# A change to a kernel

A Trainium2 kernel in raw Bass. Each change is traced through the code before it is run; then its result is given, and at the end why.

## The inputs

From the reference program:

~~~python
D_MODEL = 1024
BATCH = 1
SEQ = 512
DEPTH = 1
N_MIXERS = 2
EPS = 1e-6
DSW_PATTERNS = ((128, 1), (512, 4), (2048, 16))
DSW_GROUPS = len(DSW_PATTERNS)
DSW_HEADS = 16
DSW_HEAD_DIM = D_MODEL // DSW_HEADS
DSW_IN_DIM = 3 * DSW_GROUPS * DSW_HEADS * DSW_HEAD_DIM
GLA_HEADS = 4
GLA_DK = D_MODEL // 2
GLA_DV = D_MODEL
GLA_HK = GLA_DK // GLA_HEADS
GLA_HV = GLA_DV // GLA_HEADS
GLA_GATE_RANK = 16
GLA_TAU = 16.0
GLA_CHUNK = 64
GLA_SPLITS = (GLA_DK, 2 * GLA_DK, 2 * GLA_DK + GLA_DV, 2 * GLA_DK + GLA_DV + GLA_GATE_RANK)
GLA_IN_DIM = 2 * GLA_DK + 2 * GLA_DV + GLA_GATE_RANK
FFN_DIM = 2816
CONV_WIDTH = 3
N_ATTN_LAYERS = (DEPTH + 1) // N_MIXERS
N_GLA_LAYERS = DEPTH // N_MIXERS
kernel_name = "hybrid_dilated_attn_gla_convffn_adaln"
_drawn_inputs = setup_inputs
def setup_inputs(seed: int = 0) -> dict:
    key = jax.random.key(seed)
    ks = jax.random.split(key, 20)
    D, F = D_MODEL, FFN_DIM
    def nrm(k, shape, scale):
        return jax.random.normal(k, shape, jnp.float32) * scale
    return {
        "x": nrm(ks[0], (BATCH, SEQ, D), 1.0),
        "c": nrm(ks[1], (BATCH, D), 1.0),
        "w_ada": nrm(ks[2], (DEPTH, D, 6 * D), 0.5 * D ** -0.5),
        "b_ada": nrm(ks[3], (DEPTH, 6 * D), 0.01),
        "norm_mix": 1.0 + nrm(ks[4], (DEPTH, D), 0.01),
        "norm_ffn": 1.0 + nrm(ks[5], (DEPTH, D), 0.01),
        "attn_w_in": nrm(ks[6], (N_ATTN_LAYERS, D, DSW_IN_DIM), D ** -0.5),
        "attn_w_out": nrm(ks[7], (N_ATTN_LAYERS, D, D), D ** -0.5),
        "gla_w_in": nrm(ks[8], (N_GLA_LAYERS, D, GLA_IN_DIM), D ** -0.5),
        "gla_w_gate": nrm(ks[9], (N_GLA_LAYERS, GLA_GATE_RANK, GLA_DK), GLA_GATE_RANK ** -0.5),
        "gla_b_gate": nrm(ks[10], (N_GLA_LAYERS, GLA_DK), 0.01),
        "gla_norm": 1.0 + nrm(ks[11], (N_GLA_LAYERS, GLA_HV), 0.01),
        "gla_w_out": nrm(ks[12], (N_GLA_LAYERS, GLA_DV, D), GLA_DV ** -0.5),
        "ffn_w_up": nrm(ks[13], (DEPTH, D, 2 * F), D ** -0.5),
        "ffn_conv_w": nrm(ks[14], (DEPTH, CONV_WIDTH, F), CONV_WIDTH ** -0.5),
        "ffn_conv_b": nrm(ks[15], (DEPTH, F), 0.01),
        "ffn_w_down": nrm(ks[16], (DEPTH, F, D), F ** -0.5),
        "norm_final": 1.0 + nrm(ks[17], (D,), 0.01),
    }
def setup_inputs(seed=0):
    import zlib
    import numpy as np
    out = dict(_drawn_inputs(seed))
    spreads = {}
    factors = {'b_ada': 6.331, 'norm_mix': 8.0, 'norm_ffn': 8.0, 'ffn_conv_b': 8.0, 'norm_final': 5.746}
    for name, (base, spread) in spreads.items():
        noise = np.random.default_rng([zlib.crc32(name.encode()), seed]).standard_normal(out[name].shape)
        drawn = base * np.exp(spread * noise) if base else spread * noise
        out[name] = __import__('jax').numpy.asarray(drawn.astype(out[name].dtype))
    for name, factor in factors.items():
        out[name] = (out[name] * factor).astype(out[name].dtype)
    return out
~~~

## The kernel

This version passes the check below. Parts that the changes do not touch are left out, as marked.

~~~python
from contextlib import ExitStack
import concourse.bass as bass
from concourse import mybir
F32 = mybir.dt.float32
F32R = mybir.dt.float32r
ACT = mybir.ActivationFunctionType
ALU = mybir.AluOpType
AX = mybir.AxisListType
P = 128
T = 512
D = 1024
KT = D // P
NT = T // P
# ... lines 14 to 18 left out
HALF = T // 2
QUAD = 32
EPS = 1e-6
SCORE_SCALE = float(E) ** -0.5
MASKED = -3.0e38
ROOT_STEPS = 6
# ... lines 25 to 32 left out
MOD = 6 * KT
MIDDLE = (2, 6)
MOD1 = 2 * KT
ADA1 = ((0, 2), (2, 4), (4, 6), (6, 8))
# ... lines 37 to 49 left out
def decoder_layer(nc, x, c, w_ada, b_ada, norm_mix, norm_ffn, attn_w_in, attn_w_out,
# ... lines 51 to 60 left out
    with ctx:
        def tensor(scope, name, shape, dt=F32):
            return scope.enter_context(nc.sbuf_tensor(name, shape, dt))
        def sem(name):
            return ctx.enter_context(nc.semaphore(name))
        xT = tensor(ctx, "xT", [P, KT, T])
# ... lines 67 to 71 left out
        mask = tensor(ctx, "mask", [P, 2, HALF])
# ... lines 73 to 75 left out
        mod = tensor(ctx, "mod", [P, MOD])
        gain = tensor(ctx, "gain", [P, 2, KT])
# ... lines 78 to 91 left out
        probs = tensor(scope_a, "probs", [P, 2, 2, NT, HALF])
# ... lines 93 to 98 left out
        hh = tensor(scope_a, "hh", [P, KT, T], F32R)
        hl = tensor(scope_a, "hl", [P, KT, T], F32R)
        scope_a.close()
        scope_s = ExitStack()
        ada1 = tensor(scope_s, "ada1", [P, 2, KT, D // 2])
        acc1 = tensor(scope_s, "acc1", [P, MOD1 * P])
        x_nat = tensor(scope_s, "x_nat", [P, NT, D])
        xr_nat = tensor(scope_s, "xr_nat", [P, NT, D])
        xr = tensor(scope_s, "xr", [P, KT, T])
# ... lines 108 to 120 stand in the diff
        act_h = tensor(scope_f, "act_h", [P, FT, T], F32R)
        act_l = tensor(scope_f, "act_l", [P, FT, T], F32R)
        gate_in = tensor(scope_f, "gate_in", [P, T])
# ... lines 124 to 130 stand in the diff
        scope_e = ExitStack()
        out_n = tensor(scope_e, "out_n", [P, NT, D])
        nfin = tensor(scope_e, "nfin", [P, D])
        scope_e.close()
        banks = [ctx.enter_context(nc.psum_tensor(f"bank{i}", [P, T], F32)) for i in range(8)]
        proj, score, turn, o_acc = banks[0:2], banks[2:4], banks[4:6], banks[6:8]
# ... lines 137 to 143 stand in the diff
        cond_step, mod_step = sem("cond_step"), sem("mod_step")
        acc1_step, weighted, pool_acc1_step = sem("acc1_step"), sem("weighted"), sem("pool_acc1_step")
        start_turned = sem("start_turned")
        start_taken = sem("start_taken")
# ... lines 148 to 153 stand in the diff
        hh_done, hl_done = sem("hh_done"), sem("hl_done")
        mod1_done, mod1_taken = sem("mod1_done"), sem("mod1_taken")
        same_done = sem("same_done")
        h_ready, l_ready = sem("h_ready"), sem("l_ready")
        strip_done, strip_taken = sem("strip_done"), sem("strip_taken")
        tail_done = sem("tail_done")
        acc_step = sem("acc_step")
        y_done = sem("y_done")
        turned = [sem("turned0"), sem("turned1")]
        turn_taken = [sem("turn_taken0"), sem("turn_taken1")]
        scored, masked, nmax_done, exp_done = sem("scored"), sem("masked"), sem("nmax_done"), sem("exp_done")
        swapped, mix_dve, mix_act = sem("swapped"), sem("mix_dve"), sem("mix_act")
        scaled, pv_done = sem("scaled"), sem("pv_done")
        oa_copied, o_summed, oh_done, ol_done = sem("oa_copied"), sem("o_summed"), sem("oh_done"), sem("ol_done")
        x1_done = sem("x1_done")
        scores_seen, strip_seen = sem("scores_seen"), sem("strip_seen")
        fraw_in = [sem(f"fraw_in{i}") for i in range(FRAW)]
        fh_ready, fl_ready, fstrip_done = sem("fh_ready"), sem("fl_ready"), sem("fstrip_done")
        tap2_done, tap1_done, tap0_done = sem("tap2_done"), sem("tap1_done"), sem("tap0_done")
        gate_done, gated, act_h_done, act_l_done = sem("gate_done"), sem("gated"), sem("act_h_done"), sem("act_l_done")
        x2_done, nat_done, ssq_done, rstd_step, out_done, root_o_done, stored = (
            sem("x2_done"), sem("nat_done"), sem("ssq_done"), sem("rstd_step"), sem("out_done"),
            sem("root_o_done"), sem("stored"))
        gained, out_a_done = sem("gained"), sem("out_a_done")
# ... lines 178 to 192 left out
        out_banks = banks[0:OUT_AHEAD]
        fill_steps = [(o, t) for o in range(OUT_AHEAD) for t in range(KT - 1)]
        X1_STEPS = ([(o, slice(0, T)) for o in range(OUT_AHEAD)] +
                    [(o, slice(HALF * hf, HALF * (hf + 1))) for hf in range(2) for o in range(OUT_AHEAD, OUT_STRIPS)])
        def start_bank(c):
            return banks[(5, 6, 7, 4)[c]]
# ... lines 199 to 204 stand in the diff
            return isinstance(n, int) and n == 0
        def is_last(n):
            return isinstance(n, int) and n == PAIRS - 1
        def qkv_bank(n, par, s):
            return banks[2] if is_first(n) and s == 2 else proj[(par + s) % 2]
# ... lines 210 to 213 left out
                return None
            if is_first(n) and h < 8:
                return h // 2 + 3 if h < 6 else None
            return h // 2 + 2
# ... lines 218 to 224 stand in the diff
            return slice(at, at + n) if isinstance(at, int) else bass.ds(at, n)
        def bodies(eng, body):
            body(0, 0, True, False)
            with eng.Fori(0, (PAIRS - 2) // 2) as m:
# ... lines 229 to 232 left out
        def p_blocks(j):
            tiles = (2 * (j % 2), 2 * (j % 2) + 1)
            return [(b, part) for b in tiles for part in range(2) if not (j == 0 and b == 0 and part == 0)]
        def tile_of(t, f):
            at = slice(f, f + 1) if isinstance(f, int) else bass.ds(f, 1)
# ... lines 238 to 276 left out
        def _(sp):
            sp.dma_start(cond[:, 0, :], c_cols).then_inc(c_in, 16)
            for i in range(NT):
                sp.dma_start(x_nat[:, i, :], x_rows[i]).then_inc(x_in[i], 16)
            ada1_src = ada[:, :, 0:MOD1 * P].rearrange("p t (g n) -> p t g n", g=2)
            def load_ada1(c):
# ... lines 283 to 293 stand in the diff
            load_ada1(0)
            load_first(0)
            load_first(1)
            load_ada1(1)
# ... lines 298 to 300 left out
            def load_strips(n, first):
                for s in range(RING if first else 0, STRIPS):
                    kind, g = strip_of(s)
                    at = {"q": 0, "k": 1, "v": 2}[kind] * GROUPS * D + g * D
                    src = w_qkv[:, :, columns(sp, at + P * n, P)]
                    ada_loads = (4, 7) if first else (2, 5)
                    if s in ada_loads:
                        half = ada_loads.index(s)
                        src_ada = ada[:, half * KT // 2:(half + 1) * KT // 2, columns(sp, MOD1 * P + T * n, T)]
                    sp.wait_ge(h_ready, STRIPS * n + s - RING + 1)
                    sp.wait_ge(l_ready, STRIPS * n + s - RING + 1)
                    if at == 0:
                        sp.sem_inc(strip_seen, 1)
                    sp.dma_start(raw[:, s % RING], src).then_inc(raw_in[s % RING], 16)
                    if s in ada_loads:
# ... lines 316 to 322 stand in the diff
                load_strips(n, False)
            for o in range(OUT_STRIPS):
                g = QKV_STRIPS + o
                sp.wait_ge(h_ready, g - RING + 1)
                sp.wait_ge(l_ready, g - RING + 1)
                sp.dma_start(raw[:, g % RING], w_o[:, :, P * o:P * (o + 1)]).then_inc(raw_in[g % RING], 16)
            def up_columns(f, u):
                return w_up[:, :, columns(sp, FF * u + P * f, P)]
            for j in range(FRAW):
                sp.wait_ge(h_ready, QKV_STRIPS + OUT_STRIPS - 1 + j)
                sp.wait_ge(l_ready, QKV_STRIPS + OUT_STRIPS - 1 + j)
                sp.dma_start(raw[:, j], up_columns(0, j)).then_inc(fraw_in[j], 16)
            with sp.Fori(1, FT) as f:
                for u in range(2):
                    src = up_columns(f, u)
                    sp.wait_ge(fh_ready, 2 * f + u - FRAW + 1)
                    sp.wait_ge(fl_ready, 2 * f + u - FRAW + 1)
                    sp.dma_start(raw[:, u], src).then_inc(fraw_in[u], 16)
            with sp.Fori(0, FT // 2) as m:
                for u in range(2):
                    j = UP_STRIPS + 2 * m + u
                    src = w_down[columns(sp, 2 * m + u, 1)].rearrange("a p n -> p (a n)")
                    sp.wait_ge(fh_ready, j - FRAW + 1)
                    sp.wait_ge(fl_ready, j - FRAW + 1)
                    sp.dma_start(raw[:, u].rearrange("p t n -> p (t n)"), src).then_inc(fraw_in[u], 16)
            sp.wait_ge(act_l_done, FT)
            sp.wait_ge(fstrip_done, UP_STRIPS)
            sp.dma_start(nfin[:], norm_final.partition_broadcast(P)).then_inc(nfin_in, 16)
            for i in range(NT):
                for m, done in ((i, out_a_done), (i + NT, out_done)):
                    sp.wait_ge(done, i + 1)
                    sp.dma_start(out_rows[i][:, T * (m // 4):T * (m // 4 + 1)], out_part(out_n, m)).then_inc(stored, 16)
            sp.wait_ge(stored, 16 * 2 * NT)
        @block.gpsimd
        def _(pool):
            nc.gpsimd.memset(ident[:], 0.0).then_inc(const_done, 1)
            nc.gpsimd.memset(ones[:], 1.0).then_inc(const_done, 1)
            nc.gpsimd.memset(mask[:], 0.0).then_inc(const_done, 1)
            nc.gpsimd.memset(same[:], 0.0).then_inc(const_done, 1)
            pool.wait_ge(const_done, 4)
            nc.gpsimd.affine_select(out=ident[:], in_=ident[:], compare_op=ALU.not_equal, fill=1.0, base=0,
                                    pattern=[[-1, P]], channel_multiplier=1).then_inc(const_done, 1)
            view = same[:].rearrange("p (a i) -> p a i", i=4)
            nc.gpsimd.affine_select(out=view, in_=view, compare_op=ALU.not_equal, fill=1.0, base=0,
                                    pattern=[[0, P // 4], [-1, 4]], channel_multiplier=1).then_inc(const_done, 1)
            pool.wait_ge(const_done, 6)
            for r in range(4):
                if r:
                    pool.wait_ge(const_done, 6 + 2 * r)
                part = mask[QUAD * r:QUAD * (r + 1), 0]
                nc.gpsimd.affine_select(out=part[:, 0:P], in_=part[:, 0:P], compare_op=ALU.is_ge, fill=MASKED,
                                        base=-r, pattern=[[1, P]], channel_multiplier=-4).then_inc(const_done, 1)
                nc.gpsimd.affine_select(out=part[:, P:HALF], in_=part[:, P:HALF], compare_op=ALU.is_ge, fill=MASKED,
                                        base=r, pattern=[[-1, P]], channel_multiplier=4).then_inc(const_done, 1)
            pool.wait_ge(const_done, 14)
            for g in range(2):
                part = mask[:, 1, P * g:P * (g + 1)]
                nc.gpsimd.affine_select(out=part, in_=part, compare_op=ALU.is_ge, fill=MASKED,
                                        base=0, pattern=[[-1, P]], channel_multiplier=1).then_inc(const_done, 1)
            pool.wait_ge(norm_step, ROOT_STEPS)
            for i in (2, 3):
                nc.gpsimd.tensor_scalar(xr_nat[:, i], x_nat[:, i], root[:, ROOT_STEPS, i:i + 1], 0.0, ALU.mult, ALU.add
                                        ).then_inc(pool_xr_done, 1)
            part = acc1[:, 2 * P * ADA1[1][0]:2 * P * ADA1[1][1]]
            for t in range(1, KT):
                pool.wait_ge(weighted, t + 1)
                if t >= 2:
                    pool.wait_ge(pool_acc1_step, t - 1)
# ... lines 391 to 404 stand in the diff
            for i in range(NT):
                pe.wait_ge(x_in[i], 16)
            for t in range(KT):
                if t >= 4:
                    pe.wait_ge(start_taken, t - 3)
                for i in range(NT):
                    last = nc.tensor.transpose(banks[t % 4][:, P * i:P * (i + 1)], x_nat[:, i, P * t:P * (t + 1)], ident[:])
                last.then_inc(start_turned, 1)
            pe.wait_ge(rows_in, 5 * 16)
            nc.tensor.transpose(banks[4][:, 0:ROWS_A], rows_a[:], ident[0:ROWS_A, 0:ROWS_A])
            nc.tensor.transpose(banks[4][:, P:P + ROWS_B], rows_b[:], ident[0:ROWS_B, 0:ROWS_B]).then_inc(start_turned, 1)
            nc.tensor.matmul(banks[7][:, 0:P], same[:], same[:], start=True, stop=True).then_inc(same_done, 1)
            pe.wait_ge(xr_done, 2)
            pe.wait_ge(pool_xr_done, 2)
            for t in range(KT):
                pe.wait_ge(start_taken, KT + 2 + t - 3 if t >= 4 else KT - 3 + t)
                for i in range(NT):
                    last = nc.tensor.transpose(banks[t % 4][:, P * i:P * (i + 1)], xr_nat[:, i, P * t:P * (t + 1)], ident[:])
                last.then_inc(start_turned, 1)
            def start_modulation(c):
                lo, hi = ADA1[c]
                if c == 1:
                    pe.wait_ge(pool_acc1_step, KT - 1)
                else:
                    pe.wait_ge(acc1_step, KT * max(c, 1))
                for i in range(2 * (hi - lo)):
                    at = P * (2 * lo + i)
                    last = nc.tensor.transpose(start_bank(c)[:, P * i:P * (i + 1)], acc1[:, at:at + P],
                                               ident[:])
                last.then_inc(mod1_done, 1)
            def start_strips(tiles):
                for s, t in [(s, t) for t in tiles for s in range(RING)]:
# ... lines 437 to 443 stand in the diff
                    nc.tensor.matmul(bank[:], wl[:, s, t], hh[:, t], start=(t == 0), stop=False)
                    nc.tensor.matmul(bank[:], wh[:, s, t], hh[:, t], start=False, stop=False)
# ... lines 446 to 454 stand in the diff
                    nc.tensor.matmul(bank[:], wh[:, slot, t], xh[:, t], start=False, stop=False)
                    last = nc.tensor.matmul(bank[:], wh[:, slot, t], xl[:, t], start=False, stop=(t == KT - 1))
                return last
            def make_scores(n, par, d):
# ... lines 459 to 461 left out
                side, tiles = d // 2, (2 * (d % 2), 2 * (d % 2) + 1)
                for b in tiles:
                    at = HALF * (b % 2)
                    if side == 0:
                        lo = P * max(b - 1, 0)
                        for hd in range(2):
                            e = slice(E * hd, E * (hd + 1))
                            last = nc.tensor.matmul(score[hd][:, at + (P if b == 0 else 0):at + HALF],
# ... lines 470 to 529 left out
            def sum_squares(hf):
                pe.wait_ge(sq_added, OUT_STRIPS - 1 + (OUT_STRIPS - OUT_AHEAD) * hf)
# ... lines 532 to 535 left out
            def spread_root(hf):
                pe.wait_ge(diag_done, 2 * (hf + 1))
# ... lines 538 to 584 left out
            for hf in range(2):
                tokens = slice(HALF * hf, HALF * (hf + 1))
                for o in range(OUT_AHEAD, OUT_STRIPS):
                    if hf == 0:
                        pe.wait_ge(l_ready, QKV_STRIPS + o + 1)
                    pe.wait_ge(x1_done, o - OUT_AHEAD + 1 if hf == 0 else o + 1)
                    out_tiles(o, range(KT), tokens).then_inc(tail_done, 1)
                    if hf == 1 and o == OUT_AHEAD:
                        sum_squares(0)
                    if hf == 1 and o == OUT_STRIPS - 2:
                        spread_root(0)
            pe.wait_ge(fl_ready, 2)
            for hf in range(2):
                tokens = slice(HALF * hf, HALF * (hf + 1))
                for t in range(KT):
                    if hf == 0 and t == 3:
# ... lines 601 to 607 stand in the diff
                        last = nc.tensor.matmul(banks[j][:, tokens], wh_first[:, j, t], fl[:, t, tokens],
                                                start=False, stop=(t == KT - 1))
                        if hf == 1 and t == KT - 1:
                            last.then_inc(fstrip_done, 1)
            def up(i):
                for w in range(2):
                    for u in range(2):
# ... lines 615 to 621 left out
                        bank, slot = banks[2 * w + u], 2 * w + u
# ... lines 623 to 666 left out
        def _(act):
# ... lines 668 to 673 left out
            nc.scalar.activation(cond[:, 1], cond[:, 0], ACT.Exp, scale=-1.0).then_inc(cond_step, 1)
# ... lines 675 to 678 left out
            act.wait_ge(const_done, 4)
# ... lines 680 to 684 left out
            for t in range(KT):
                act.wait_ge(start_turned, t + 1)
                nc.scalar.activation(xT[:, t], banks[t % 4][:], ACT.Copy).then_inc(start_taken, 1)
            act.wait_ge(start_turned, KT + 1)
            nc.scalar.activation(cols_a[:], banks[4][:, 0:ROWS_A], ACT.Copy).then_inc(start_taken, 1)
            nc.scalar.activation(cols_b[:], banks[4][:, P:P + ROWS_B], ACT.Copy).then_inc(start_taken, 1)
            for t in range(KT):
                act.wait_ge(start_turned, KT + 2 + t)
                nc.scalar.activation(xr[:, t], banks[t % 4][:], ACT.Copy).then_inc(start_taken, 1)
# ... lines 694 to 704 left out
            def weigh_ada1(t):
                act.wait_ge(ada1_in[4 + t // 2], 32)
                for k in (t, t + 1):
                    nc.scalar.activation(ada1_slice(1, k), ada1_slice(1, k), ACT.Copy, scale=cond[:, 4, k:k + 1]
                                         ).then_inc(weighted, 1)
            def start_high(c):
                act.wait_ge(mod_step, 2 * (c + 1))
                for t in range(*ADA1[c]):
# ... lines 713 to 728 stand in the diff
                act.wait_ge(turned[1], turns_before(n) + use + 1)
                nc.scalar.activation(dst, turn[1][:], ACT.Copy).then_inc(turn_taken[1], 1)
            def body(n, par, project, attend):
                before = 2 if project else 0
                for h in range(HALVES):
# ... lines 734 to 749 left out
                    if attend:
                        if h in SCORE_AT:
# ... lines 752 to 754 left out
                            for b in (2 * (d % 2), 2 * (d % 2) + 1):
                                for hd in range(2):
                                    tile = probs[:, hd, side, b, (P if d == 0 and b == 0 else 0):HALF]
                                    last = nc.scalar.activation(tile, tile, ACT.Exp, bias=nmax[:, side, b, hd:hd + 1],
                                                                scale=SCORE_SCALE, accum_out=stat[:, side, b, 1, hd:hd + 1])
                            last.then_inc(exp_done, 1)
                        if h == 8:
                            act.wait_ge(mix_dve, MIX_STEPS * (n - 1) + 3)
                            nc.scalar.activation(mix[:, 3:5], mix[:, 1:3], ACT.Exp, scale=SCORE_SCALE).then_inc(mix_act, 1)
# ... lines 764 to 778 left out
            def square(e):
                o, tokens = X1_STEPS[e]
                act.wait_ge(x1_done, e + 1)
                if e >= 3:
                    act.wait_ge(sq_added, e - 2)
                nc.scalar.activation(sq2[:, e % 2, tokens] if e else sq_sum[:], xT[:, o, tokens], ACT.Square
# ... lines 785 to 796 stand in the diff
            for e in range(4, 8):
                square(e)
                if e == 5:
# ... lines 800 to 824 left out
            def up(i):
                for w in range(2):
                    f = 2 * i + w
                    for u in range(2):
# ... lines 829 to 832 left out
                        if u == 1:
                            act.wait_ge(fstrip_done, j)
                            nc.scalar.activation(gate_in[:], banks[2 * w][:], ACT.Identity, bias=tap(3, f),
                                                 scale=tap(2, f)).then_inc(tap2_done, 1)
# ... lines 837 to 854 left out
            for i in range(NT):
                act.wait_ge(gained, NT)
                act.wait_ge(rstd_step, 3 * (i // 2) + 3)
                nc.scalar.activation(out_part(out_n, i), out_part(out_n, i), ACT.Copy,
                                     scale=root[:, ROOT_STEPS, 2 * NT + i:2 * NT + i + 1]).then_inc(out_a_done, 1)
        @block.vector
        def _(dve):
            dve.wait_ge(cond_step, 1)
            nc.vector.tensor_scalar(cond[:, 2], cond[:, 1], 1.0, None, ALU.add).then_inc(cond_step, 1)
# ... lines 864 to 866 left out
            nc.vector.tensor_tensor(cond[:, 4], cond[:, 0], cond[:, 3], ALU.mult).then_inc(cond_step, 1)
            dve.wait_ge(cond_step, 4)
            def accumulate(c):
                lo, hi = ADA1[c]
# ... lines 871 to 877 stand in the diff
                    else:
                        dve.wait_ge(acc1_step, KT * max(c - 1, 0) + t)
                        nc.vector.scalar_tensor_tensor(part, ada1_slice(c, t), cond[:, 4, t:t + 1], part,
                                                       ALU.mult, ALU.add).then_inc(acc1_step, 1)
            def add_square(e):
                tokens = X1_STEPS[e][1]
# ... lines 884 to 886 left out
                nc.vector.tensor_tensor(sq_sum[:, tokens], sq_sum[:, tokens], sq2[:, e % 2, tokens], ALU.add
                                        ).then_inc(sq_added, 1)
            def inverse_root(q, sums, lo, hi):
                v, y, r = root[:, 1, lo:hi], root[:, 3, lo:hi], root[:, ROOT_STEPS, lo:hi]
                nc.vector.tensor_scalar(v, sums, 1.0 / D, EPS, ALU.mult, ALU.add).then_inc(norm_step, 1)
# ... lines 892 to 894 left out
                nc.vector.tensor_tensor(root[:, 4, lo:hi], y, y, ALU.mult).then_inc(norm_step, 1)
                dve.wait_ge(norm_step, ROOT_STEPS * q + 3)
                nc.vector.tensor_tensor(root[:, 5, lo:hi], root[:, 4, lo:hi], v, ALU.mult).then_inc(norm_step, 1)
                dve.wait_ge(norm_step, ROOT_STEPS * q + 4)
                nc.vector.tensor_scalar(root[:, 0, lo:hi], root[:, 5, lo:hi], -0.5, 1.5, ALU.mult, ALU.add
                                        ).then_inc(norm_step, 1)
                dve.wait_ge(norm_step, ROOT_STEPS * q + 5)
                nc.vector.tensor_tensor(r, y, root[:, 0, lo:hi], ALU.mult).then_inc(norm_step, 1)
                dve.wait_ge(norm_step, ROOT_STEPS * (q + 1))
            dve.wait_ge(row_squares, NT)
            inverse_root(0, root[:, 0, 0:NT], 0, NT)
# ... lines 906 to 918 stand in the diff
            def split_qkv(n, s):
                split_l(h_ready, STRIPS * n + s + 1, raw[:, s % RING], wh[:, qkv_slot(n, s)],
                        wl[:, qkv_slot(n, s)], l_ready)
            dve.sem_inc(masked, 1)
            dve.sem_inc(o_summed, 1)
            def start_gains(c):
                lo, hi = ADA1[c]
                dve.wait_ge(mod1_done, c + 1)
                nc.vector.tensor_reduce(of_tiles(mod_raw, lo, hi),
                                        start_bank(c)[:].rearrange("p (g t n) -> p g t n", g=2, n=P), AX.X, ALU.add
# ... lines 929 to 931 left out
                nc.vector.tensor_tensor(of_tiles(mod, lo, hi), of_tiles(mod_raw, lo, hi), of_tiles(cols_a, lo, hi), ALU.add
                                        ).then_inc(mod_step, 1)
                dve.wait_ge(mod_step, 2 * c + 1)
                nc.vector.scalar_tensor_tensor(gain[:, 0, lo:hi], mod[:, KT + lo:KT + hi], 1.0,
                                               cols_a[:, MOD + lo:MOD + hi], ALU.add, ALU.mult).then_inc(mod_step, 1)
                dve.wait_ge(mod_step, 2 * (c + 1))
            def start_tiles(c):
# ... lines 939 to 948 stand in the diff
            accumulate(0)
            split_qkv(0, 0)
# ... lines 951 to 956 stand in the diff
            start_gains(2)
            accumulate(3)
            start_gains(3)
# ... lines 960 to 963 left out
            def mask_scores(n, d):
# ... lines 965 to 967 left out
                for b in (2 * (d % 2), 2 * (d % 2) + 1):
                    lo = P if d == 0 and b == 0 else 0
                    for hd in range(2):
                        last = nc.vector.tensor_tensor_reduce(
                            probs[:, hd, side, b, lo:HALF], score[hd][:, HALF * (b % 2) + lo:HALF * (b % 2 + 1)],
# ... lines 973 to 976 left out
                nc.vector.tensor_scalar(nmax[:, side, b:b + 2], stat[:, side, b:b + 2, 0], -SCORE_SCALE, None,
                                        ALU.mult).then_inc(nmax_done, 1)
# ... lines 979 to 986 left out
            def body(n, par, project, attend):
                before = 2 if project else 0
                for h in range(HALVES):
# ... lines 990 to 1014 left out
                    if attend:
                        if h in SCORE_AT:
                            mask_scores(n, SCORE_AT[h])
                        if h == 8:
# ... lines 1019 to 1028 left out
                            nc.vector.tensor_tensor(mix[:, 1], stat[:, :, :, 0], mix[:, 0], ALU.subtract).then_inc(mix_dve, 1)
                            nc.vector.tensor_tensor(mix[:, 2], swap[:, ::-1, :, 0], mix[:, 0],
                                                    ALU.subtract).then_inc(mix_dve, 1)
                        if h == 9:
                            dve.wait_ge(mix_act, n)
                            nc.vector.tensor_tensor(mix[:, 5], stat[:, :, :, 1], mix[:, 3], ALU.mult).then_inc(mix_dve, 1)
                            nc.vector.tensor_tensor(mix[:, 6], swap[:, ::-1, :, 1], mix[:, 4], ALU.mult).then_inc(mix_dve, 1)
                            dve.wait_ge(mix_dve, MIX_STEPS * (n - 1) + 5)
                            nc.vector.tensor_tensor(mix[:, 7], mix[:, 5], mix[:, 6], ALU.add).then_inc(mix_dve, 1)
# ... lines 1038 to 1040 left out
                            nc.vector.tensor_tensor(mix[:, 5], mix[:, 3], mix[:, 8], ALU.mult).then_inc(mix_dve, 1)
# ... lines 1042 to 1052 left out
                if attend:
                    dve.wait_ge(oa_copied, n)
                    nat = "p (b j r) -> p b j r"
                    nc.vector.tensor_tensor(o_sum[:].rearrange(nat, b=NT, r=4), o_a[:].rearrange(nat, b=NT, r=4),
                                            o_acc[1][:].rearrange("p (r b j) -> p b j r", b=NT, r=4),
                                            ALU.add).then_inc(o_summed, 1)
                    dve.wait_ge(oh_done, n)
                    at = bass.ds(n - 1, 1)
                    nc.vector.tensor_tensor(ol[:, at].rearrange("p a n -> p (a n)"), o_sum[:],
                                            oh[:, at].rearrange("p a n -> p (a n)").bitcast(F32),
                                            ALU.subtract).then_inc(ol_done, 1)
# ... lines 1064 to 1067 left out
            dve.wait_ge(mod_step, 2 * len(ADA1) + 1)
            nc.vector.scalar_tensor_tensor(gain[:, 1], mod[:, 4 * KT:5 * KT], 1.0, cols_a[:, MOD + KT:MOD + 2 * KT],
                                           ALU.add, ALU.mult).then_inc(mod_step, 1)
            dve.wait_ge(mod_step, 2 * len(ADA1) + 2)
            def add_attention(e):
                o, tokens = X1_STEPS[e]
# ... lines 1074 to 1077 left out
                nc.vector.scalar_tensor_tensor(xT[:, o, tokens], out_banks[o % 4][:, tokens],
                                               mod[:, 2 * KT + o:2 * KT + o + 1], xT[:, o, tokens],
                                               ALU.mult, ALU.add).then_inc(x1_done, 1)
                if e not in (0, 1, 8):
                    add_square(e - 1)
            def second_root(hf):
                lo = NT + 2 * hf
                dve.wait_ge(sq_summed, hf + 1)
                inverse_root(1 + hf, squares[:, 2 * hf:2 * hf + 2], lo, lo + 2)
                for i in (2 * hf, 2 * hf + 1):
                    nc.vector.tensor_scalar(diag[:, P * i:P * (i + 1)], ident[:], root[:, ROOT_STEPS, NT + i:NT + i + 1],
                                            None, ALU.mult).then_inc(diag_done, 1)
            def second_norm(hf, t):
# ... lines 1091 to 1100 stand in the diff
            for e in range(4, 8):
                add_attention(e)
                if e == 5:
                    split_first(split_l, 0, fl_ready, wl)
# ... lines 1105 to 1123 left out
            def gate_branch(f, w):
                dve.wait_ge(gate_done, f + 1)
                dve.wait_ge(fstrip_done, 2 * f + 2)
                nc.vector.tensor_tensor(gate[:], gate[:], banks[2 * w + 1][:], ALU.mult).then_inc(gated, 1)
                dve.wait_ge(act_h_done, f + 1)
                nc.vector.tensor_tensor(tile_of(act_l, f), gate[:], tile_of(act_h, f).bitcast(F32),
                                        ALU.subtract).then_inc(act_l_done, 1)
            def up(i):
                for w in range(2):
                    f = 2 * i + w
                    for u in range(2):
# ... lines 1135 to 1137 left out
                        if u == 1:
                            for back, done, before in ((1, tap1_done, tap2_done), (2, tap0_done, tap1_done)):
                                dve.wait_ge(before, f + 1)
                                nc.vector.scalar_tensor_tensor(gate_in[:, back:T], banks[2 * w][:, 0:T - back],
                                                               tap(2 - back, f), gate_in[:, back:T],
                                                               ALU.mult, ALU.add).then_inc(done, 1)
# ... lines 1144 to 1151 left out
            def add_ffn(o, tokens=slice(0, T)):
                dve.wait_ge(y_done, o + 1)
                nc.vector.scalar_tensor_tensor(xT[:, o, tokens], y_bank(o)[:, tokens], mod[:, 5 * KT + o:5 * KT + o + 1],
                                               xT[:, o, tokens], ALU.mult, ALU.add).then_inc(x2_done, 1)
            def last_root(pair):
# ... lines 1157 to 1159 left out
                nc.vector.tensor_tensor(root[:, 0, lo:lo + 2], ssq_o[:, at, 0], ssq_o[:, at, 1], ALU.add).then_inc(rstd_step, 1)
# ... lines 1161 to 1209 left out
~~~

## The check

Each version is built for the chip and then run in the instruction-level simulator with its race detector on. The run must end, and the outputs must be finite and agree with the reference within bounds. A version can fail by a data race, a semaphore race, a deadlock, NaN or inf, wrong values, a read of memory that it has not written, or a refusal by the build. The simulator fills memory that was never written with NaN and refuses most reads of bytes that still belong to an earlier tile. The race detector takes semaphore waits and drains, with what follows from them, as order. Queue order serves between TensorE's matmuls and transposes, except in the row-tile case below; on another engine it does not order a compute instruction's write after an earlier compute instruction's read, whatever the distance. It also counts as data races, when nothing orders them, two engines on one PSUM bank and 32-partition quadrant, reads included; two matmuls from different row tiles of one tiling mode into one bank and quadrant; and two Pool instructions in which different Q7 cores both read or both write the same 16 partitions, the cores being counted from each operand's start partition. A wait on an engine's compute instruction covers its earlier compute instructions. Most reads of SBUF or PSUM bytes last written under another tensor's name are refused, padding included.

## Change 1, to the kernel above

~~~diff
--- before.py
+++ after.py
@@ -108,13 +108,14 @@
         rows_a = tensor(scope_s, "rows_a", [ROWS_A, P])
         rows_b = tensor(scope_s, "rows_b", [ROWS_B, P])
         xn = tensor(scope_s, "xn", [P, 2, T])
+        other = tensor(scope_s, "other", [P, P])
         same = tensor(scope_s, "same", [4, P])
         scope_s.close()
         scope_f = ExitStack()
         sq2 = tensor(scope_f, "sq2", [P, 2, T])
         sq_sum = tensor(scope_f, "sq_sum", [P, T])
         diag = tensor(scope_f, "diag", [P, T])
-        xn2 = tensor(scope_f, "xn2", [P, 2, HALF])
+        xn2 = tensor(scope_f, "xn2", [P, 4, HALF])
         xs2 = tensor(scope_f, "xs2", [P, 2, HALF])
         fh = tensor(scope_f, "fh", [P, KT, T], F32R)
         fl = tensor(scope_f, "fl", [P, KT, T], F32R)
@@ -124,7 +125,7 @@
         gate = tensor(scope_f, "gate", [P, T])
         scope_f.close()
         scope_g = ExitStack()
-        tensor(scope_g, "below_act_h", [P, (2 + 1 + 1 + 2 + 2 * KT) * T])
+        tensor(scope_g, "below_act_h", [P, (2 + 1 + 1 + 2 + 1 + 2 * KT) * T])
         wh_first = tensor(scope_g, "wh_first", [P, 2, KT, P], F32R)
         wl_first = tensor(scope_g, "wl_first", [P, 2, KT, P], F32R)
         scope_g.close()
@@ -137,7 +138,7 @@
         squares = banks[5]
         x_in = [sem(f"x_in{i}") for i in range(NT)]
         c_in, rows_in, nfin_in = sem("c_in"), sem("rows_in"), sem("nfin_in")
-        ada1_in = [sem(f"ada1_in{i}") for i in range(KT)]
+        ada1_in = [sem(f"ada1_in{i}") for i in range(len(ADA1) * KT // 2)]
         raw_in = [sem(f"raw_in{i}") for i in range(RING)]
         ada_in = sem("ada_in")
         const_done = sem("const_done")
@@ -148,6 +149,8 @@
         sq_done, sq_summed, sq_added = sem("sq_done"), sem("sq_summed"), sem("sq_added")
         row_squares = sem("row_squares")
         norm_step, root_done = sem("norm_step"), sem("root_done")
+        low_done = [sem("low_done0"), sem("low_done1")]
+        middle_xn, middle_low = sem("middle_xn"), sem("middle_low")
         pool_xr_done, shifted = sem("pool_xr_done"), sem("shifted")
         xr_done, diag_done, spread_done = sem("xr_done"), sem("diag_done"), sem("spread_done")
         xn_done = sem("xn_done")
@@ -199,6 +202,12 @@
         BACK_AT = {4: (0,), 5: (1,), 6: (2, 3), 7: (4, 5, 6, 7)}
         def out_part(t, m):
             return t[:, m % 4, T * (m // 4):T * (m // 4 + 1)]
+        def outer_before(t):
+            return t if t < MIDDLE[1] else t - (MIDDLE[1] - MIDDLE[0])
+        def low_of(t):
+            if MIDDLE[0] <= t < MIDDLE[1]:
+                return middle_low, t - MIDDLE[0] + 1
+            return hl_done, outer_before(t) + 1
         def y_bank(o):
             return banks[(o + 4) % 8]
         def is_first(n):
@@ -218,7 +227,9 @@
         def out_slot(o):
             return {2: 3, 3: 2}.get(o, o % FRING)
         def ada1_slice(c, t):
-            return ada1[:, c % 2, t]
+            if c < 2:
+                return ada1[:, c, t]
+            return (x_nat, xr_nat)[c - 2][:, t // 2, D // 2 * (t % 2):D // 2 * (t % 2 + 1)]
         def of_tiles(t, lo, hi):
             return t[:, 0:MOD1].rearrange("p (g t) -> p g t", g=2)[:, :, lo:hi]
         def columns(eng, at, n):
@@ -283,11 +294,13 @@
                 lo, hi = ADA1[c]
                 for t in range(KT):
                     if c == 2:
-                        sp.wait_ge(acc1_step, t + 1)
+                        sp.wait_ge(xr_done, 2)
+                        sp.wait_ge(pool_xr_done, 2)
+                        sp.wait_ge(start_turned, KT)
                     if c == 3:
-                        sp.wait_ge(pool_acc1_step, max(t, 1))
+                        sp.wait_ge(start_turned, 2 * KT + 1)
                     sp.dma_start(ada1_slice(c, t).rearrange("p (g n) -> p g n", g=2), ada1_src[:, t, :, P * lo:P * hi]
-                                 ).then_inc(ada1_in[4 * (c % 2) + t // 2], 16)
+                                 ).then_inc(ada1_in[4 * c + t // 2], 16)
             def load_first(s):
                 sp.dma_start(raw[:, s], w_qkv[:, :, 2 * GROUPS * D + s * D:2 * GROUPS * D + s * D + P]
                              ).then_inc(raw_in[s], 16)
@@ -316,7 +329,7 @@
                         if not (first and half == 0):
                             sp.wait_ge(acc_step, KT * n + 4 * half)
                         elif first:
-                            sp.wait_ge(hl_done, KT)
+                            sp.wait_ge(*low_of(KT - 1))
                         sp.dma_start(ada_raw[:], src_ada).then_inc(ada_in, 16)
             load_strips(0, True)
             with sp.Fori(1, PAIRS) as n:
@@ -391,14 +404,15 @@
                 nc.gpsimd.tensor_tensor(part, ada1_slice(1, 0) if t == 1 else part, ada1_slice(1, t), ALU.add
                                         ).then_inc(pool_acc1_step, 1)
             for t in range(*MIDDLE):
-                pool.wait_ge(xn_done, t + 1)
-                nc.gpsimd.tensor_tensor(hl[:, t], xn[:, t % 2], hh[:, t].bitcast(F32), ALU.subtract).then_inc(hl_done, 1)
+                pool.wait_ge(middle_xn, t - MIDDLE[0] + 1)
+                nc.gpsimd.tensor_tensor(hl[:, t], xn[:, t % 2], hh[:, t].bitcast(F32), ALU.subtract
+                                        ).then_inc(middle_low, 1)
             for hf in range(2):
-                for t in range(KT):
-                    pool.wait_ge(shifted, KT * hf + t + 1)
-                    nc.gpsimd.tensor_tensor(fl[:, t, HALF * hf:HALF * (hf + 1)], xs2[:, t % 2],
-                                            fh[:, t, HALF * hf:HALF * (hf + 1)].bitcast(F32), ALU.subtract
-                                            ).then_inc(hl_done, 1)
+                for t in range(0, KT, 2):
+                    tokens = slice(HALF * hf, HALF * (hf + 1))
+                    pool.wait_ge(shifted, (KT * hf + t) // 2 + 1)
+                    nc.gpsimd.tensor_tensor(fl[:, t, tokens], xs2[:, t // 2 % 2], fh[:, t, tokens].bitcast(F32),
+                                            ALU.subtract).then_inc(low_done[0], 1)
         @block.tensor
         def _(pe):
             pe.wait_ge(const_done, 16)
@@ -437,7 +451,7 @@
                     if t == 0:
                         pe.wait_ge(l_ready, s + 1)
                     if s == 0:
-                        pe.wait_ge(hl_done, t + 1)
+                        pe.wait_ge(*low_of(t))
                     bank = qkv_bank(0, 0, s)
                     if t == 0:
                         pe.wait_ge(start_taken, 2 * KT + 2)
@@ -446,9 +460,13 @@
                     last = nc.tensor.matmul(bank[:], wh[:, s, t], hl[:, t], start=False, stop=(t == KT - 1))
                     if t == KT - 1:
                         last.then_inc(strip_done, 1)
-            for c, tiles in enumerate(ADA1):
-                start_modulation(c)
-                start_strips(range(*tiles))
+            start_modulation(0)
+            start_strips((0, 1))
+            start_modulation(1)
+            start_modulation(2)
+            start_strips((2, 3))
+            start_modulation(3)
+            start_strips((4, 5, 6, 7))
             def half_strip(bank, slot, half, xh, xl):
                 for t in range(half * KT // 2, (half + 1) * KT // 2):
                     nc.tensor.matmul(bank[:], wl[:, slot, t], xh[:, t], start=(t == 0), stop=False)
@@ -601,7 +619,7 @@
                         sum_squares(1)
                     if hf == 0 and t == 6:
                         spread_root(1)
-                    pe.wait_ge(hl_done, KT * (hf + 1) + t + 1)
+                    pe.wait_ge(low_done[t % 2], (KT * hf + t) // 2 + 1)
                     for j in range(2):
                         nc.tensor.matmul(banks[j][:, tokens], wl_first[:, j, t], fh[:, t, tokens], start=(t == 0), stop=False)
                         nc.tensor.matmul(banks[j][:, tokens], wh_first[:, j, t], fh[:, t, tokens], start=False, stop=False)
@@ -713,16 +731,17 @@
                     nc.scalar.activation(hh[:, t], xr[:, t], ACT.Identity, bias=mod[:, t:t + 1],
                                          scale=gain[:, 0, t:t + 1]).then_inc(hh_done, 1)
                     if t in range(*MIDDLE):
-                        act.wait_ge(hl_done, t - 1)
+                        act.wait_ge(*low_of(t - 2))
                         nc.scalar.activation(xn[:, t % 2], xr[:, t], ACT.Identity, bias=mod[:, t:t + 1],
-                                             scale=gain[:, 0, t:t + 1]).then_inc(xn_done, 1)
+                                             scale=gain[:, 0, t:t + 1]).then_inc(middle_xn, 1)
             split_qkv(0, 0)
             split_qkv(0, 1)
             weigh_ada1(0)
+            weigh_ada1(2)
             start_high(0)
-            for t in (2, 4, 6):
-                weigh_ada1(t)
             split_qkv(0, 2)
+            weigh_ada1(4)
+            weigh_ada1(6)
             for c in (1, 2, 3):
                 start_high(c)
             def take_turn(n, use, dst):
@@ -785,12 +804,14 @@
                                      ).then_inc(sq_done, 1)
             def high_part(hf, t):
                 tokens = slice(HALF * hf, HALF * (hf + 1))
-                act.wait_ge(xn_done, KT * (hf + 1) + t + 1)
+                n = KT * hf + t
+                act.wait_ge(xn_done, outer_before(KT) + n + 1)
                 shift = mod[:, 3 * KT + t:3 * KT + t + 1]
-                nc.scalar.activation(fh[:, t, tokens], xn2[:, t % 2], ACT.Identity, bias=shift).then_inc(hh_done, 1)
-                if KT * hf + t >= 2:
-                    act.wait_ge(hl_done, KT * (hf + 1) + t - 1)
-                nc.scalar.activation(xs2[:, t % 2], xn2[:, t % 2], ACT.Identity, bias=shift).then_inc(shifted, 1)
+                nc.scalar.activation(fh[:, t, tokens], xn2[:, t % 4], ACT.Identity, bias=shift).then_inc(hh_done, 1)
+                if t % 2 == 0:
+                    if n >= 4:
+                        act.wait_ge(low_done[0], (n - 4) // 2 + 1)
+                    nc.scalar.activation(xs2[:, t // 2 % 2], xn2[:, t % 4], ACT.Identity, bias=shift).then_inc(shifted, 1)
             for o in range(OUT_AHEAD):
                 split_out(split_h, OUT_AHEAD + o, h_ready, wh)
                 square(o)
@@ -871,7 +892,7 @@
                 part = acc1[:, 2 * P * lo:2 * P * hi]
                 for t in range(KT):
                     if t % 2 == 0:
-                        dve.wait_ge(ada1_in[4 * (c % 2) + t // 2], 32 * (1 + c // 2))
+                        dve.wait_ge(ada1_in[4 * c + t // 2], 32)
                     if t == 0:
                         nc.vector.tensor_scalar(part, ada1_slice(c, 0), cond[:, 4, 0:1], None, ALU.mult
                                                 ).then_inc(acc1_step, 1)
@@ -906,13 +927,6 @@
             for i in range(2):
                 nc.vector.tensor_scalar(xr_nat[:, i], x_nat[:, i], root[:, ROOT_STEPS, i:i + 1], None, ALU.mult
                                         ).then_inc(xr_done, 1)
-            dve.wait_ge(same_done, 1)
-            dve.wait_ge(const_done, 16)
-            nc.vector.tensor_scalar(xn[:, 0, 0:P], banks[7][:, 0:P], 1.0, -MASKED, ALU.subtract, ALU.mult
-                                    ).then_inc(same_done, 1)
-            dve.wait_ge(same_done, 2)
-            nc.vector.tensor_tensor(mask[:, 1, P:HALF], mask[:, 1, P:HALF], xn[:, 0, 0:P], ALU.min).then_inc(same_done, 1)
-            dve.wait_ge(same_done, 3)
             def split_l(ready, value, src, high, dst, done):
                 dve.wait_ge(ready, value)
                 nc.vector.tensor_tensor(dst, src, high.bitcast(F32), ALU.subtract).then_inc(done, 1)
@@ -939,10 +953,10 @@
                 for t in range(*ADA1[c]):
                     dve.wait_ge(start_taken, KT + 2 + t + 1)
                     if t >= 2:
-                        dve.wait_ge(hl_done, t - 1)
+                        dve.wait_ge(*low_of(t - 2))
                     nc.vector.tensor_scalar(xn[:, t % 2], xr[:, t], gain[:, 0, t:t + 1], mod[:, t:t + 1],
                                             ALU.mult, ALU.add).then_inc(xn_done, 1)
-                    dve.wait_ge(xn_done, t + 1)
+                    dve.wait_ge(xn_done, outer_before(t) + 1)
                     dve.wait_ge(hh_done, t + 1)
                     nc.vector.tensor_tensor(hl[:, t], xn[:, t % 2], hh[:, t].bitcast(F32), ALU.subtract
                                             ).then_inc(hl_done, 1)
@@ -951,6 +965,12 @@
             start_gains(0)
             split_qkv(0, 1)
             start_tiles(0)
+            dve.wait_ge(same_done, 1)
+            dve.wait_ge(const_done, 16)
+            nc.vector.tensor_scalar(other[:], banks[7][:, 0:P], 1.0, -MASKED, ALU.subtract, ALU.mult).then_inc(same_done, 1)
+            dve.wait_ge(same_done, 2)
+            nc.vector.tensor_tensor(mask[:, 1, P:HALF], mask[:, 1, P:HALF], other[:], ALU.min).then_inc(same_done, 1)
+            dve.wait_ge(same_done, 3)
             split_qkv(0, 2)
             accumulate(2)
             start_gains(1)
@@ -1091,10 +1111,17 @@
                 tokens = slice(HALF * hf, HALF * (hf + 1))
                 if t == 0:
                     dve.wait_ge(spread_done, hf + 1)
-                if KT * hf + t >= 2:
-                    dve.wait_ge(shifted, KT * hf + t - 1)
-                nc.vector.scalar_tensor_tensor(xn2[:, t % 2], xT[:, t, tokens], gain[:, 1, t:t + 1],
+                n = KT * hf + t
+                if n >= 4:
+                    dve.wait_ge(low_done[1] if t % 2 else shifted, (n - 4) // 2 + 1)
+                nc.vector.scalar_tensor_tensor(xn2[:, t % 4], xT[:, t, tokens], gain[:, 1, t:t + 1],
                                                o_acc[hf][:, 0:HALF], ALU.mult, ALU.mult).then_inc(xn_done, 1)
+                if t in (2, 4, 6, 7):
+                    odd = t - 1 if t < 7 else 7
+                    dve.wait_ge(hh_done, KT * (hf + 1) + odd + 1)
+                    nc.vector.scalar_tensor_tensor(fl[:, odd, tokens], xn2[:, odd % 4], mod[:, 3 * KT + odd:3 * KT + odd + 1],
+                                                   fh[:, odd, tokens].bitcast(F32), ALU.add, ALU.subtract
+                                                   ).then_inc(low_done[1], 1)
             for o in range(OUT_AHEAD):
                 add_attention(o)
                 split_out(split_l, OUT_AHEAD + o, l_ready, wl)
~~~

### Trace

1. The diff, in order.
- `other` [P,P] joins scope_s before `same`; `xn2` goes from 2 to 4 halves; `below_act_h` gains one T.
- `ada1_in` grows from 8 to 16; `low_done` (two), `middle_xn`, `middle_low` are added; `outer_before`, `low_of` are helpers.
- `ada1_slice` sends c=2 to `x_nat` and c=3 to `xr_nat`; the load waits change.
- `ada_raw`'s first wait, Pool's middle and `fl` loops, and the PE waits change; PE start order is unrolled.
- ACT: `start_high`, order of `weigh_ada1`, `high_part`. DVE: `accumulate` wait, mask block moved, `start_tiles`, `second_norm`.

2. Layout. Is `below_act_h` right? In units of T: `sq2` 2, `sq_sum` 1, `diag` 1, `xn2` 4*256/512 = 2, `xs2` 1, `fh`+`fl` 16. The new expression 2+1+1+2+1+2*KT is the same 23, so `wh_first` still starts at `act_h`. Scope_s grows 512 bytes per partition and scope_f 2048; the lines that would give totals or neighbours are left out.

3. `x_nat` reuse. `ada1_slice(2, t)` is `x_nat[:, t//2, 512*(t%2):...]`: t=0 is row 0 columns 0 to 511, t=7 is row 3 columns 512 to 1023, each 512 wide like `ada1`. Who still reads old x? DVE for rows 0,1 (`xr_done` 2), Pool for rows 2,3 (`pool_xr_done` 2), PE transposes (`start_turned` KT = 8). Row squares precede `xr_done` through `dve.wait_ge(row_squares, NT)`. The load waits for all of them, so the overwrite is ordered.

4. `xr_nat` reuse. PE increments `start_turned` 8 times for x, once for rows, 8 times for xr: 17. The c=3 load waits 2*KT+1 = 17, after the last transpose. Could SP block a load that 17 needs? The row loads are not printed, but the old c=3 wait on `pool_acc1_step` already depended on `weighted`, issued on ACT after the row turns; the c=2 load needs only 8, before rows. No new cycle follows.

5. `ada1_in`. Index 4*c + t//2 takes two loads of 16 each. `accumulate(2)` at t=0 waits index 8 for 32, `accumulate(3)` at t=6 waits index 15 for 32, and `weigh_ada1(6)` waits index 7. Only the full 32 is used, which the Trainium skill's DMA page requires for landed data with two transfers on one semaphore. `ada1[:, 0:2]` is no longer overwritten, so the dropped `acc1_step` and `pool_acc1_step` waits guarded nothing that remains.

6. First low parts. `low_of`: t=0 gives hl_done 1, t=1 hl_done 2, t=2..5 middle_low 1..4, t=6 hl_done 3, t=7 hl_done 4. DVE makes 0,1,6,7 and Pool 2..5, so each semaphore has one producer. ACT at t=2 waits hl_done 1 before writing `xn[:,0]`; t=4 waits middle_low 1; DVE at t=6 waits middle_low 3 and at t=7 middle_low 4. DVE's `xn_done` waits are 1,2,3,4. Pool's `middle_xn` covers the earlier `hh` activation.

7. `ada_raw` waits `low_of(7)` = hl_done 4. Does this cover Pool's reads of `xn`? Tile 7 on DVE waited middle_low 4 and hh_done 8, hence yes, with ACT's reads of `xr` and the modulation transposes too.

8. Mask block. It used `xn[:, 0, 0:P]`; now DVE writes `other`, waits same_done 2, then reads it. Bank 7 is later written by `start_modulation(2)`, after `acc1_step` 16. `accumulate(2)` follows the block on DVE, and the block waited same_done 3, so PE's write comes after the read. The removed const_done wait returns before the first mask use; the printed steps between need neither ident nor mask.

9. Start order. PE: mod 0, strips 0,1, mod 1, mod 2, strips 2,3, mod 3, strips 4..7. Does DVE block it? strips 0,1 need `l_ready` 3 from `split_qkv(0, 2)` and hl_done 2, both before `accumulate(2)`; mod 2 needs 16, issued before `start_gains(1)`; `start_gains(2)` needs mod1_done 3, which precedes strips 2,3; mod 3 needs 24 from `accumulate(3)` after `start_gains(2)`. On ACT, `start_high(0)` needs `mod_step` 2, which rests on c=0 alone; weigh 4 and 6 then release Pool's sum for mod 1. No cycle in the printed order.

10. Second norm, xn2. Slot t%4 is reused from n=4. n=4 waits shifted 1, n=8 shifted 3, n=14 shifted 6, each the activation of n-4, and it covers the earlier `fh` read. Odd: n=5 waits low_done[1] 1, n=7 2, n=9 3, n=15 6. Odd low parts are issued at t=2,4,6,7 for 1,3,5,7, so count 1 exists before n=5, 2 before n=7, 4 at the end of hf 0.

11. Does DVE read its own fresh `xn2[odd]` unordered? It waits `hh_done` 8(hf+1)+odd+1; ACT's `high_part` waited `xn_done` 4+n+1 for that tile, so the write's completion is implied. At t=7 odd is 7: the write is issued first, ACT proceeds, count 16 or 24 arrives. The formula (xn2 + shift) - fh equals xs2 - fh, legal with one [P,1] scalar and SBUF inputs from partition 0.

12. Even tiles. xs2 slot t//2%2: n=4 waits low_done[0] 1 (n=0), n=8 waits 3 (n=4, same slot 0). Pool waits shifted (8hf+t)/2+1: 1..8. PE waits low_done[t%2] at 1,1,2,2,... up to 8,8, matching both producers; `fh` is ordered through shifted or hh_done.

13. Deadlock with PE's root work? `sum_squares(1)` sits at t=3 after tile 2, and tile 1's low part now comes with second_norm(0,2), which tile 2 needed anyway. `spread_root(1)` at t=6 follows tile 5, whose low part comes at second_norm(0,6), before second_norm(1,0) needs spread_done 2. ACT's and DVE's exact interleaving of squares and parts is left out, so the new DVE wait on high_part(0,1) at t=2 closes only as far as printed.

14. Forecast. No printed count disagrees. The riskiest new access is the DMA into `xr_nat`, closed by `sp.wait_ge(start_turned, 2 * KT + 1)`; the remaining doubt is unseen interleaving and layout. A pass is expected.

Verdict before the run: it passes the check (chance of passing: 77 in 100).

### Result

The version passed the check.

## Why change 1 passed

A near version failed with a semaphore race:

~~~text
SemaphoreRace: DVE (I-4196) increments semaphore 148:xn_done from 6 to 7 and is not ordered after Pool (I-436)'s wait for it >= 6, which can be met by Activation (I-3264) (incremented it to 6) and also by this update: on hardware the wait may pass after either.
~~~

From that version to this one (the hunks that bear on the fault; 3 others are left out):

~~~diff
--- before.py
+++ after.py
@@ -151,4 +151,5 @@
         norm_step, root_done = sem("norm_step"), sem("root_done")
         low_done = [sem("low_done0"), sem("low_done1")]
+        middle_xn, middle_low = sem("middle_xn"), sem("middle_low")
         pool_xr_done, shifted = sem("pool_xr_done"), sem("shifted")
         xr_done, diag_done, spread_done = sem("xr_done"), sem("diag_done"), sem("spread_done")
@@ -202,4 +203,10 @@
         def out_part(t, m):
             return t[:, m % 4, T * (m // 4):T * (m // 4 + 1)]
+        def outer_before(t):
+            return t if t < MIDDLE[1] else t - (MIDDLE[1] - MIDDLE[0])
+        def low_of(t):
+            if MIDDLE[0] <= t < MIDDLE[1]:
+                return middle_low, t - MIDDLE[0] + 1
+            return hl_done, outer_before(t) + 1
         def y_bank(o):
             return banks[(o + 4) % 8]
@@ -398,6 +405,7 @@
                                         ).then_inc(pool_acc1_step, 1)
             for t in range(*MIDDLE):
-                pool.wait_ge(xn_done, t + 1)
-                nc.gpsimd.tensor_tensor(hl[:, t], xn[:, t % 2], hh[:, t].bitcast(F32), ALU.subtract).then_inc(hl_done, 1)
+                pool.wait_ge(middle_xn, t - MIDDLE[0] + 1)
+                nc.gpsimd.tensor_tensor(hl[:, t], xn[:, t % 2], hh[:, t].bitcast(F32), ALU.subtract
+                                        ).then_inc(middle_low, 1)
             for hf in range(2):
                 for t in range(0, KT, 2):
@@ -444,5 +452,5 @@
                         pe.wait_ge(l_ready, s + 1)
                     if s == 0:
-                        pe.wait_ge(hl_done, t + 1)
+                        pe.wait_ge(*low_of(t))
                     bank = qkv_bank(0, 0, s)
                     if t == 0:
@@ -724,7 +732,7 @@
                                          scale=gain[:, 0, t:t + 1]).then_inc(hh_done, 1)
                     if t in range(*MIDDLE):
-                        act.wait_ge(hl_done, t - 1)
+                        act.wait_ge(*low_of(t - 2))
                         nc.scalar.activation(xn[:, t % 2], xr[:, t], ACT.Identity, bias=mod[:, t:t + 1],
-                                             scale=gain[:, 0, t:t + 1]).then_inc(xn_done, 1)
+                                             scale=gain[:, 0, t:t + 1]).then_inc(middle_xn, 1)
             split_qkv(0, 0)
             split_qkv(0, 1)
@@ -946,8 +954,8 @@
                     dve.wait_ge(start_taken, KT + 2 + t + 1)
                     if t >= 2:
-                        dve.wait_ge(hl_done, t - 1)
+                        dve.wait_ge(*low_of(t - 2))
                     nc.vector.tensor_scalar(xn[:, t % 2], xr[:, t], gain[:, 0, t:t + 1], mod[:, t:t + 1],
                                             ALU.mult, ALU.add).then_inc(xn_done, 1)
-                    dve.wait_ge(xn_done, t + 1)
+                    dve.wait_ge(xn_done, outer_before(t) + 1)
                     dve.wait_ge(hh_done, t + 1)
                     nc.vector.tensor_tensor(hl[:, t], xn[:, t % 2], hh[:, t].bitcast(F32), ALU.subtract
~~~

The weakest place is the hand-over of `xn` between ACT, DVE and Pool. In the kernel before the change, both ACT (tiles 2 to 5) and DVE (tiles 0, 1, 6, 7) incremented `xn_done`. Pool's `pool.wait_ge(xn_done, t + 1)` was safe because PE ran `start_strips` for tiles 4 and 5, with their `hl_done` waits up to 6, before `start_modulation(3)`. DVE's tile 6 needs the gains from that modulation, so its increment followed Pool's wait for 6.

The change moves `start_modulation(3)` ahead of tiles 4 to 7. Only the `start_strips` calls for tiles 0 to 3 then precede it, so it implies a low-part count of 4. DVE's tile 6 itself waited only for `hl_done` 5, Pool's tile 4, while Pool's wait for `xn_done` 6 belongs to tile 5.

The near version's message names that pair: Activation's increment to 6, DVE's from 6 to 7, Pool's wait for 6.

In the passing version ACT increments `middle_xn` and Pool waits `middle_xn`, `t - MIDDLE[0] + 1` (1 to 4). DVE alone increments `xn_done`, and `low_of` splits the low counts the same way. The deciding rule: a wait must not be open to an increment that it does not count, by which it can also be met, and that is ordered neither after the wait nor after the increments it counts.

On a chip. No chip run of this version is shown, and a pass in the simulator leaves that open.

The trace in hindsight. The forecast was right. Step 6 decided it: it recounted `low_of` as `hl_done` 1, 2, 3, 4 and `middle_low` 1 to 4, one producer each, and gave Pool's wait to `middle_xn`. Step 9 looked only for a cycle in the new PE order and did not see that the move drops the cover that `hl_done` 6 gave the old counts, so why the split was needed stayed unsaid. Step 9's `l_ready` 3 rests on `RING`, whose value is left out. Steps 2 and 13 rested on left-out layout and interleaving; the pass settles both doubts for the simulator.

To carry over. When a change moves one engine's work earlier, check each semaphore with two incrementing engines: the moved order may have been what kept the second engine's increment behind another engine's wait.
